# A change to a kernel

A Trainium2 kernel in raw Bass. Each change is traced through the code before it is run; then its result is given, and at the end why.

## The inputs

From the reference program:

~~~python
D_MODEL = 1024
BATCH = 1
SEQ = 256
DEPTH = 2
CHUNK = 64
MEM_LEN = 256
EPS = 1e-6
ROPE_THETA = 10000.0
MIX_WIDTH = D_MODEL // 2
A_HEAD_DIM = 64
A_HEADS = MIX_WIDTH // A_HEAD_DIM
A_KV_HEADS = A_HEADS // 4
A_WINDOW = 128
A_WIN_CHUNKS = A_WINDOW // CHUNK
B_BLOCK = 128
B_GROUPS = 4
B_GROUP_DIM = MIX_WIDTH // B_GROUPS
C_GROUPS = 8
C_CONV = 3
N_BRANCH = 3
X_HEADS = 4
X_HEAD_DIM = D_MODEL // X_HEADS
N_GROUPS = 4
EXPERTS_PER_GROUP = 8
N_EXPERTS = N_GROUPS * EXPERTS_PER_GROUP
TOP_K = 2
EXPERT_FF = D_MODEL // 2
MOE_BLOCK = 128
IN_WIDTHS = (A_HEADS * A_HEAD_DIM, A_KV_HEADS * A_HEAD_DIM, A_KV_HEADS * A_HEAD_DIM,
             MIX_WIDTH, MIX_WIDTH, MIX_WIDTH, MIX_WIDTH, MIX_WIDTH, N_BRANCH * D_MODEL)
IN_TOTAL = (A_HEADS + 2 * A_KV_HEADS) * A_HEAD_DIM + 5 * MIX_WIDTH + N_BRANCH * D_MODEL
kernel_name = 'hybrid_chunk_causal_swa_gmlp_shortconv_hmoe'
_drawn_inputs = setup_inputs
def setup_inputs(seed: int = 0) -> dict:
    key = jax.random.key(seed)
    ks = jax.random.split(key, 27)
    L, D = DEPTH, D_MODEL
    def nrm(k, shape, scale):
        return jax.random.normal(k, shape, jnp.float32) * scale
    return {
        'x': nrm(ks[0], (BATCH, SEQ, D), 1.0),
        'mem': nrm(ks[1], (BATCH, MEM_LEN, D), 1.0),
        'positions': jnp.broadcast_to(jnp.arange(SEQ, dtype=jnp.int32), (BATCH, SEQ)),
        'mix_norm': 1.0 + nrm(ks[2], (L, D), 0.05),
        'w_in': nrm(ks[3], (L, D, IN_TOTAL), D ** -0.5),
        'b_gate': nrm(ks[4], (L, N_BRANCH * D), 0.1),
        'attn_sinks': nrm(ks[5], (L, A_HEADS), 0.5),
        'gmlp_ln_g': 1.0 + nrm(ks[6], (L, MIX_WIDTH), 0.05),
        'gmlp_ln_b': nrm(ks[7], (L, MIX_WIDTH), 0.02),
        'gmlp_w_s': nrm(ks[8], (L, B_GROUPS, B_BLOCK, B_BLOCK), B_BLOCK ** -0.5),
        'gmlp_b_s': 1.0 + nrm(ks[9], (L, B_GROUPS, B_BLOCK), 0.1),
        'conv_w': nrm(ks[10], (L, C_CONV, MIX_WIDTH), C_CONV ** -0.5),
        'w_branch': nrm(ks[11], (L, N_BRANCH, MIX_WIDTH, D), MIX_WIDTH ** -0.5),
        'w_out': nrm(ks[12], (L, D, D), D ** -0.5),
        'xattn_norm': 1.0 + nrm(ks[13], (L, D), 0.05),
        'mem_norm': 1.0 + nrm(ks[14], (L, D), 0.05),
        'w_xq': nrm(ks[15], (L, D, D), D ** -0.5),
        'w_xkv': nrm(ks[16], (L, D, 2 * D), D ** -0.5),
        'w_xo': nrm(ks[17], (L, D, D), D ** -0.5),
        'ffn_norm': 1.0 + nrm(ks[18], (L, D), 0.05),
        'w_router_group': nrm(ks[19], (L, D, N_GROUPS), D ** -0.5),
        'b_router_group': nrm(ks[20], (L, N_GROUPS), 0.01),
        'w_router_expert': nrm(ks[21], (L, D, N_EXPERTS), D ** -0.5),
        'b_router_expert': nrm(ks[22], (L, N_EXPERTS), 0.01),
        'w_expert_in': nrm(ks[23], (L, N_EXPERTS, D, 2 * EXPERT_FF), D ** -0.5),
        'w_expert_out': nrm(ks[24], (L, N_EXPERTS, EXPERT_FF, D), EXPERT_FF ** -0.5),
        'final_norm': 1.0 + nrm(ks[25], (D,), 0.05),
    }
def setup_inputs(seed=0):
    import zlib
    import numpy as np
    out = dict(_drawn_inputs(seed))
    spreads = {}
    factors = {'attn_sinks': 8.0,
     'xattn_norm': 3.108,
     'mem_norm': 3.115,
     'b_router_expert': 2.929,
     'b_router_group': 3.493}
    for name, (base, spread) in spreads.items():
        noise = np.random.default_rng([zlib.crc32(name.encode()), seed]).standard_normal(out[name].shape)
        drawn = base * np.exp(spread * noise) if base else spread * noise
        out[name] = __import__('jax').numpy.asarray(drawn.astype(out[name].dtype))
    for name, factor in factors.items():
        out[name] = (out[name] * factor).astype(out[name].dtype)
    return out
~~~

## The kernel

This version passes the check below. Parts that the changes do not touch are left out, as marked.

~~~python
from contextlib import ExitStack
import numpy as np
import concourse.bass as bass
from concourse import mybir
F32 = mybir.dt.float32
F32R = mybir.dt.float32r
I32 = mybir.dt.int32
ALU = mybir.AluOpType
ACT = mybir.ActivationFunctionType
AX = mybir.AxisListType
P = 128
D = 1024
T = 256
L = 2
KC = D // P
TB = T // P
MW = 512
# ... lines 18 to 25 left out
R = 6
UNIT = 4096
# ... lines 28 to 34 left out
ROW_MN, ROW_MIX, ROW_GATE, ROW_CONV, ROW_XN, ROW_FF = 0, 8, 16, 40, 52, 60
ROWS = 68
# ... lines 37 to 43 left out
    for layer in range(L):
# ... lines 45 to 70 left out
    for layer in range(L):
# ... lines 72 to 106 left out
JOB = plan_jobs()
# ... lines 108 to 116 left out
def trunk(nc, A, out):
    with ExitStack() as ctx:
        def sb(name, shape, dt=F32):
            return ctx.enter_context(nc.sbuf_tensor(name, shape, dt))
        def sem(name):
            return ctx.enter_context(nc.semaphore(name))
# ... lines 123 to 125 left out
        ring, ring_at = placed("ring", [P, R, UNIT])
        xT = sb("xT", [P, KC, T])
        AW = 10640
        h_hi, hhi_at = placed("h_hi", [P, KC, T], F32R)
        w_hi, whi_at = placed("w_hi", [P, HI, UNIT // 2], F32R)
        hT, hT_at = placed("hT", [P, KC, T])
# ... lines 132 to 134 left out
        psum = ctx.enter_context(nc.psum_tensor("banks", [P, 8, 512], F32))
        cst = sb("cst", [P, C_END])
        ones = sb("ones", [P, P])
        cosT = sb("cosT", [P, T])
        sinT = sb("sinT", [P, T])
        vec = sb("vec", [P, L, ROWS])
# ... lines 141 to 159 left out
        zero = sb("zero", [P, P])
# ... lines 161 to 183 left out
        w_lo = over("w_lo", ring_at, 0, R, UNIT)
# ... lines 185 to 194 left out
        m_lo = over("m_lo", arena_at, 2048, KC, T)
        m_hi = over("m_hi", arena_at, 4480, KC, T)
# ... lines 197 to 215 left out
        vg = region(3456, TB, MW)
# ... lines 217 to 256 left out
        slot_loaded = [sem(f"slot_loaded{i}") for i in range(R)]
        spare_loaded = [sem(f"spare_loaded{i}") for i in range(4)]
        def expert_place(layer, n):
            first = n < R
            if R <= n < R + SPARE[layer]:
                return None, n - R
            u = FIRST_EXPERT[layer] + n - (0 if first else SPARE[layer])
            return u, u % R
        def extra_unit(layer):
            return FIRST_EXPERT[layer] + EXTRA_AT - SPARE[layer]
        def unit_at(layer, r):
# ... lines 268 to 274 stand in the diff
            "sig_ready", "sig_used", "merged_full", "merged_high", "merged_ready", "kv_made", "k_made",
            "rooted", "diag_ready", "mem_rstd_ready", "mhat_ready", "mhat_stored", "mhat_loaded", "m_high", "m_ready", "next_kv_loaded",
            "xsq_ready", "xsq_biased", "xrms_ready", "qx_ready", "qx_second", "xs_shifted", "xs_exped", "xprob_ready", "xprobT_ready", "o_high", "o_ready", "htok_high", "htok_ready", "gff_loaded", "wr_scaled", "ssq_ready", "ssq_biased", "rms_ready", "rstd_ready", "r_shift",
            "r_exp", "mask_ready", "order_ready", "second_chosen", "second_gathered", "extra_ready", "span_ready", "table_ready", "out_ready", "stored", "consts_ready", "raw_high", "raw_ready",
            "w_high", "w_split")}
        def moe_sems(tag):
            return {n: sem(f"{n}_{tag}") for n in (
# ... lines 282 to 289 left out
        def piece_view(tensor, layer, unit, half):
            kc = MC if unit.startswith("br") else KC
            n = 256 if unit == "kv" else 512
            if layer and unit in KV_UNITS:
                flat = (kv_weight_lo if tensor is w_lo else kv_weight)[:, 0:kc * n]
            else:
                flat = tensor[:, UNIT_NO[layer, unit] % R, 0:kc * n]
            return flat.rearrange("p (k n) -> p k n", k=kc)[:, :, half * 256:half * 256 + 256]
        def high_view(layer, unit, half):
            kc = MC if unit.startswith("br") else KC
            buffer = half if layer and unit in KV_UNITS else PIECE_NO[layer, unit, half] % HI
            return w_hi[:, buffer, 0:kc * 256].rearrange("p (k n) -> p k n", k=kc)
# ... lines 302 to 305 left out
        def job_begin(pe, layer, name, i=0):
            bank, _, before = JOB[layer, name, i]
            if before:
                pe.wait_ge(bank_free[bank], before)
            return psum[:, bank, :]
        def job_wait(eng, layer, name, i=0):
            bank, ready, _ = JOB[layer, name, i]
            eng.wait_ge(S["acc_ready"], ready)
            return psum[:, bank, :]
        def free(layer, name, i=0):
# ... lines 316 to 318 left out
        def _(sp):
            def cols(w, a, b):
                return w.rearrange("(k p) n -> p k n", p=P)[:, :, a:b]
            def source(layer, name):
                if name in ("q", "kv", "u", "vg", "cx", "cb", "cc"):
                    a = {"q": 0, "kv": 512, "u": 768, "vg": 1280, "cx": 1792, "cb": 2304, "cc": 2816}[name]
                    return cols(A["w_in"][layer], a, a + (256 if name == "kv" else 512))
                if name.startswith("gate"):
                    a = 3328 + int(name[4]) * D + int(name[5]) * 512
                    return cols(A["w_in"][layer], a, a + 512)
                if name.startswith("br"):
                    h = int(name[3])
                    return cols(A["w_branch"][layer, int(name[2])], h * 512, h * 512 + 512)
                w, a = {"wo": ("w_out", 0), "xk": ("w_xkv", 0), "xv": ("w_xkv", D), "xq": ("w_xq", 0),
                        "xo": ("w_xo", 0)}[name[:2]]
                a += int(name[2]) * 512
                return cols(A[w][layer], a, a + 512)
            def slot_is_free(u):
# ... lines 337 to 339 left out
                if before:
                    layer, name = before[0]
                    sp.wait_ge(S["acc_ready"], piece_job(layer, name, 0 if name == "kv" else 1)[1])
                else:
                    layer = max(i for i in range(L) if FIRST_EXPERT[i] <= u - R)
                    sp.wait_ge(S["units_used"], 3 * NE * layer + unit_at(layer, u - R - FIRST_EXPERT[layer]) + 1)
            def load_dense(layer, name):
                u = UNIT_NO[layer, name]
                src = source(layer, name)
                slot_is_free(u)
                _, kc, n = src.shape
# ... lines 351 to 358 stand in the diff
                            (A["xattn_norm"], ROW_XN), (A["ffn_norm"], ROW_FF)):
                rows = src.rearrange("l (r p) -> r l p", p=P)
                sp.dma_start(vecrows[at:at + rows.shape[0], :, :], rows).then_inc(S["rows_loaded"], 16)
            sp.dma_start(posrow[:, :], A["positions"].broadcast_to([P, T])).then_inc(S["rows_loaded"], 16)
            for name in KV_UNITS[2:]:
                load_dense(0, name)
            def router_loads(layer):
                sp.dma_start(wr[:, :, 0:NG], A["w_router_group"][layer].rearrange("(k p) n -> p k n", p=P)).then_inc(S["wr_loaded"], 16)
                sp.dma_start(wr[:, :, NG:], A["w_router_expert"][layer].rearrange("(k p) n -> p k n", p=P)).then_inc(S["wr_loaded"], 16)
            def gating_loads(layer):
                sp.dma_start(wsr[:, :, :], A["gmlp_w_s"][layer].rearrange("g i j -> i g j")).then_inc(S["ws_loaded"], 16)
                sp.dma_start(lnt[:, 0, :], A["gmlp_ln_g"][layer:layer + 1].broadcast_to([P, MW])).then_inc(S["ln_loaded"], 16)
                sp.dma_start(lnt[:, 1, :], A["gmlp_ln_b"][layer:layer + 1].broadcast_to([P, MW])).then_inc(S["ln_loaded"], 16)
                sp.dma_start(bs[0:1, :], A["gmlp_b_s"][layer].rearrange("g i -> (g i)").unsqueeze(0)).then_inc(S["ln_loaded"], 16)
            for layer in range(L):
                for name in MIX_UNITS[3:] if layer else MIX_UNITS:
                    if name == "u":
                        sp.dma_start(sinks[:, :, :], A["attn_sinks"].unsqueeze(0).broadcast_to([P, L, 8])).then_inc(S["small_loaded"], 16)
                        sp.dma_start(rbias[:, :, 0:NG], A["b_router_group"].unsqueeze(0).broadcast_to([P, L, NG])).then_inc(S["small_loaded"], 16)
                        sp.dma_start(rbias[:, :, NG:], A["b_router_expert"].unsqueeze(0).broadcast_to([P, L, NE])).then_inc(S["small_loaded"], 16)
                        for l in range(L):
# ... lines 380 to 396 stand in the diff
                    load_dense(layer, name)
                    if name == "wo1" and layer == L - 1:
                        sp.wait_ge(S["vn_ready"], L)
                        sp.dma_start(final_row, A["final_norm"].unsqueeze(0).broadcast_to([P, D])).then_inc(S["rows_loaded"], 16)
# ... lines 401 to 422 left out
                sp.wait_ge(S["acc_ready"], JOB[layer, "br21", 1][1])
                sp.wait_ge(S["merged_ready"], 4 * layer + 4)
                spare_load(0)
                for n in range(R):
                    if n == 4:
                        sp.wait_ge(S["acc_ready"], JOB[layer, "xpv", 3][1])
                        spare_load(3)
                    ring_unit(n)
                    if n == R - 1 and SPARE[layer] > 1:
                        sp.wait_ge(S["acc_ready"], piece_job(layer, "xo1", 1)[1])
# ... lines 433 to 438 left out
                def next_kv_load(j):
                    name = KV_UNITS[j]
                    if j:
                        sp.wait_ge(S["acc_ready"], piece_job(layer + 1, KV_UNITS[j - 1], 1)[1])
# ... lines 443 to 445 left out
                    sp.dma_start(kv_weight.rearrange("p (k n) -> p k n", k=KC), source(layer + 1, name)).then_inc(S["next_kv_loaded"], 16)
# ... lines 447 to 476 left out
        def _(pool):
            pool.memset(ones[:, :], 1.0).then_inc(S["pool_step"], 1)
        @block.scalar
        def _(act):
            steps = [0]
            def link(ins):
                steps[0] += 1
                ins.then_inc(S["act_step"], 1)
                act.wait_ge(S["act_step"], steps[0])
            def post(ins, stage):
                link(ins)
                act.sem_inc(S[stage], 1)
            split = [0]
            def split_to(layer, unit, half, ahead=2):
                while split[0] <= ahead_of(layer, unit, half, ahead):
                    n = split[0]
                    key = PIECES[n]
                    early = lambda piece: piece[0] > 0 and piece[1] in KV_UNITS
                    if early(key):
                        j = KV_UNITS.index(key[1])
                        act.wait_ge(S["next_kv_loaded"], 16 * (j + 1))
                        if j == 0:
                            act.wait_ge(S["units_used"], 3 * NE * (key[0] - 1) + R + 3)
                        else:
                            act.wait_ge(S["acc_ready"], piece_job(*PIECES[n - 2])[1])
                    else:
                        u = UNIT_NO[key[:2]]
                        act.wait_ge(slot_loaded[u % R], 16 * (u // R + 1))
                        if n >= HI:
                            before = PIECES[n - HI]
                            act.wait_ge(S["acc_ready"], piece_job(*((before[0], KV_UNITS[-1], 1) if early(before) else before))[1])
                    post(act.copy(high_view(*key), piece_view(ring, *key)), "w_high")
                    split[0] += 1
            act.dma_start(cst[:, 0:P], A["cst"][:, 0:P]).then_inc(S["ident_loaded"], 16)
            rows = A["mem_norm"].rearrange("l (r p) -> r l p", p=P)
            act.dma_start(vecrows[ROW_MN:ROW_MN + KC, :, :], rows).then_inc(S["mn_loaded"], 16)
            act.dma_start(cst[:, P:], A["cst"][:, P:]).then_inc(S["cst_loaded"], 16)
# ... lines 514 to 522 left out
            n_norm, n_full, n_x = [0], [0], [0]
            def token_roots(layer):
# ... lines 525 to 528 left out
                for tb in range(TB):
                    post(act.activation(rms_tok[:, tb:tb + 1], ssq[:, 2 + tb:3 + tb], ACT.Sqrt, bias=ssq_bias[:, tb:tb + 1],
                                        scale=1.0 / D), "rms_ready")
                n_x[0] += 1
            def x_squares():
                for i in range(4):
                    act.wait_ge(S["x_ready"], 4 * n_x[0] + i + 1)
                    post(act.activation(hT[:, 2 * i:2 * i + 2, :], xT[:, 2 * i:2 * i + 2, :], ACT.Square), "sq_ready")
                n_x[0] += 1
# ... lines 538 to 557 stand in the diff
                    post(act.activation(vx[:, tb, i * 256:i * 256 + 256], acc[:, tb, :], ACT.Copy,
                                        scale=mem_rstd_tok[:, tb:tb + 1]), "kv_made")
                act.sem_inc(free(0, "xv", i), 1)
            def token_squares(raw, sums, roots):
                for tb in range(TB):
# ... lines 563 to 580 stand in the diff
                act.wait_ge(S["m_ready"], 2 * i + 2)
                evac(0, "mem", i, mem_T[:, 2 * i:2 * i + 2, :], "mem_ready")
            split_to(0, "xk1", 1, ahead=0)
            act.wait_ge(S["x_loaded"], 16)
            token_squares(x_raw, x_ssq, x_rms)
            acc = job_wait(act, 0, "memnorm")
            post(act.copy(mem_rstd, acc[:, 0:T]), "mem_rstd_ready")
            act.sem_inc(free(0, "memnorm"), 1)
            split_to(0, "xv0", 0, ahead=0)
            for i in range(4):
                evac(0, "x", i, xT[:, 2 * i:2 * i + 2, :], "x_ready")
            n_x[0] += 1
            acc = job_wait(act, 0, "norm0")
# ... lines 594 to 613 stand in the diff
                    for i in range(4):
                        act.wait_ge(S["x_ready"], 4 * n_x[0] + i + 1)
                        for k in (2 * i, 2 * i + 1):
                            link(act.activation(raw_hi[:, k, :], xT[:, k, :], ACT.Copy, scale=vec[:, layer, ROW_MIX + k:ROW_MIX + k + 1]))
                        act.sem_inc(S["raw_high"], 1)
                    x_squares()
                    x_root(layer, "norm0")
                    split_to(layer, "kv", 0, ahead=1)
                for i in range(2):
# ... lines 623 to 629 stand in the diff
                    acc = job_wait(act, layer, "rtok")
                    link(act.copy(mix_rstd_tok, acc[:, 0:2 * P].rearrange("p (t q) -> p t q", t=TB)[:, :, 0]))
                    act.sem_inc(free(layer, "rtok"), 1)
                    acc = job_wait(act, layer, "v").rearrange("p (t c) -> p t c", t=2)
                    for tb in range(TB):
                        link(act.activation(vtok[:, tb, :], acc[:, tb, P:], ACT.Copy, scale=mix_rstd_tok[:, tb:tb + 1]))
# ... lines 636 to 682 left out
                for h in range(2):
                    for i in range(3):
                        for j in range(2):
                            split_to(layer, f"gate{i}{h}", j)
                            if (i, h, j) == (2, 1, 0):
                                act.wait_ge(S["acc_ready"], JOB[layer, "br01", 1][1])
# ... lines 689 to 709 left out
                for i in range(4):
# ... lines 711 to 715 left out
                    act.sem_inc(S["h_high"], 1)
# ... lines 717 to 723 left out
                for tb in range(TB):
                    post(act.activation(xrms[:, tb:tb + 1], xsq[:, 2 + tb:3 + tb], ACT.Sqrt, bias=xsq_bias[:, tb:tb + 1],
                                        scale=1.0 / D), "xrms_ready")
# ... lines 727 to 774 left out
                def next_kv(n):
                    if n == KV_CAST_IN[0] - 1:
                        act.wait_ge(S["mhat_loaded"], 16)
                        act.wait_ge(S["units_used"], 3 * NE * layer + R + 3)
# ... lines 779 to 787 left out
                def experts(Q, turn, ne, n0, after=lambda e: None, banks=GATHER, second=0):
                    for k in range(KC):
                        act.wait_ge(Q["gathered"], turn * 4 + (k // 2 + 1))
                        act.activation(xTe[:, k, 0:ne * SL], psum[:, banks[k // 2], k % 2 * T:k % 2 * T + ne * SL], ACT.Copy,
                                       scale=gff[:, layer, k:k + 1]).then_inc(Q["xe_ready"], 1)
                    for e in range(ne + second):
                        act.wait_ge(Q["gu_ready"], n0 + (e + 1))
                        act.activation(sg, psum[:, 4, (e % 2) * T:(e % 2) * T + P], ACT.Silu).then_inc(Q["silu_ready"], 1)
                        act.wait_ge(Q["swt_turned"], n0 + (e + 1))
                        act.copy(swt, psum[:, 7, 0:T]).then_inc(Q["swt_ready"], 1)
# ... lines 798 to 814 left out
            for j in range(4):
                acc = two(job_wait(act, L - 1, "moe", j))
# ... lines 817 to 830 left out
        def _(dve):
            steps = [0]
            def link(ins):
                steps[0] += 1
                ins.then_inc(S["dve_step"], 1)
                dve.wait_ge(S["dve_step"], steps[0])
            def post(ins, stage):
                link(ins)
                dve.sem_inc(S[stage], 1)
            split = [0]
            def split_to(layer, unit, half, ahead=2):
                while split[0] <= ahead_of(layer, unit, half, ahead):
                    key = PIECES[split[0]]
                    dve.wait_ge(S["w_high"], split[0] + 1)
                    post(dve.tensor_tensor(piece_view(w_lo, *key), piece_view(ring, *key), high_view(*key).bitcast(F32),
                                           ALU.subtract), "w_split")
                    split[0] += 1
# ... lines 848 to 859 left out
            def norm(col, layer, split_low, invert=True, between=None):
# ... lines 861 to 866 left out
                for i in range(5):
                    for k in (2 * i, 2 * i + 1) if i < 4 else ():
                        ins = dve.scalar_tensor_tensor(hT[:, k, :], xT[:, k, :], vec[:, layer, col + k:col + k + 1], rstd,
                                                       ALU.mult, ALU.mult)
                        if k % 2:
                            post(ins, "h_full")
                    if i == 2 and between:
                        split_to(layer, *between, ahead=0)
                    if split_low and i:
                        n_high[0] += 1
# ... lines 877 to 896 stand in the diff
                                       ALU.mult), "k_made")
                dve.sem_inc(free(0, "xk", i), 1)
            def token_diag(n, tok, roots, diag):
                dve.wait_ge(S["rooted"], n)
# ... lines 901 to 904 left out
            def angle_rows():
                dve.wait_ge(S["rows_loaded"], 16 * 6)
                dve.wait_ge(S["cst_loaded"], 16)
                link(dve.tensor_copy(ang, posrow[:, :]))
                link(dve.tensor_scalar(ang, ang, inv, None, ALU.mult))
            def angle_table(dst, ahead):
                C1, C2 = 6.28125, 0.0019350051879882812
                C3 = 2 * np.pi - C1 - C2
                link(dve.tensor_scalar(turns_f, ang, 1.0 / (2 * np.pi), ahead, ALU.mult, ALU.add))
                link(dve.tensor_copy(posrow[:, :], turns_f))
                link(dve.tensor_copy(turns_f, posrow[:, :]))
                link(dve.scalar_tensor_tensor(dst, turns_f, -C1, ang, ALU.mult, ALU.add))
                link(dve.scalar_tensor_tensor(dst, turns_f, -C2, dst, ALU.mult, ALU.add))
                link(dve.scalar_tensor_tensor(dst, turns_f, -C3, dst, ALU.mult, ALU.add))
                if ahead:
                    link(dve.tensor_scalar(dst, dst, np.pi / 2, None, ALU.add))
                link(dve.tensor_scalar(turns_f, dst, float(np.pi), -2 * np.pi, ALU.is_gt, ALU.mult))
                link(dve.tensor_tensor(dst, dst, turns_f, ALU.add))
                link(dve.tensor_scalar(turns_f, dst, -float(np.pi), 2 * np.pi, ALU.is_lt, ALU.mult))
                link(dve.tensor_tensor(dst, dst, turns_f, ALU.add))
                post(dve.tensor_scalar(dst, dst, 3.1415925, -3.1415925, ALU.min, ALU.max), "angles")
            acc = job_wait(dve, 0, "first")
# ... lines 927 to 943 stand in the diff
                post(dve.tensor_copy(vec[:, i, at:], acc[:, at:ROWS]), "vec_ready")
                dve.sem_inc(free(0, "vec", i), 1)
            split_to(0, "xk1", 1, ahead=0)
            token_diag(2, x_rstd_tok, x_rms, x_diag)
# ... lines 948 to 954 stand in the diff
            k_part(3)
            for i in range(4):
                dve.wait_ge(S["mem_ready"], i + 1)
                part = mem_T[:, 2 * i:2 * i + 2, :]
                post(dve.tensor_tensor(part, part, mem_rstd.unsqueeze(1).broadcast_to([P, 2, T]), ALU.mult), "mhat_ready")
# ... lines 960 to 963 left out
                dve.sem_inc(free(layer, name, i), 1)
            for layer in range(L):
                if layer:
# ... lines 967 to 984 stand in the diff
                sin2 = sinT[:, :].unsqueeze(1).broadcast_to([P, 2, T])
                tmp = two(stat[:, :])
                dve.wait_ge(S["rope_ready"], 2)
# ... lines 988 to 1010 left out
                dve.wait_ge(S["small_loaded"], 48)
# ... lines 1012 to 1112 left out
                def x_low(i):
                    n_high[0] += 1
                    dve.wait_ge(S["h_high"], n_high[0])
# ... lines 1116 to 1141 left out
                def scale(i):
# ... lines 1143 to 1207 left out
                def token_low(r):
                    half, pair = r // 2, r % 2
                    part = lambda v, tb: v[:, tb, r * T:(r + 1) * T].rearrange("t (k p) -> t k p", k=2)
                    for tb in range(TB):
                        dve.wait_ge(S["htok_high"], 4 * layer + 2 * half + tb + 1)
                        acc = job_wait(dve, layer, "htok", 2 * half + tb).rearrange("t (p k) -> t k p", k=4)
                        dve.scalar_tensor_tensor(part(htok_lo, tb), acc[:, 2 * pair:2 * pair + 2, :], rstd_tok[:, tb:tb + 1],
                                                 part(htok_hi, tb).bitcast(F32), ALU.mult, ALU.subtract).then_inc(S["htok_ready"], 1)
# ... lines 1216 to 1224 left out
                def experts(Q, turn, ne, n0, s0, build, weigh, after=lambda e: None, second=0):
# ... lines 1226 to 1236 left out
                    for e in range(ne + second):
                        dve.wait_ge(Q["silu_ready"], n0 + (e + 1))
                        dve.tensor_tensor(hh, sg, psum[:, 4, (e % 2) * T + P:(e % 2) * T + T], ALU.mult).then_inc(Q["hid_ready"], 1)
# ... lines 1240 to 1245 left out
                        dve.tensor_copy(ysb, psum[:, 5, 0:T]).then_inc(Q["y_copied"], 1)
# ... lines 1247 to 1265 left out
                def main_turn(turn, before=lambda: None, after=lambda e: None):
                    def build():
                        Q = main_sems
# ... lines 1269 to 1338 left out
                def table():
                    acc = job_wait(dve, layer, "table")
                    link(dve.tensor_copy(tabi[0:1, 0:33], acc[0:1, T:T + 33]))
                    dve.sem_inc(free(layer, "table"), 1)
# ... lines 1343 to 1352 left out
                def extra_turn():
                    count = dve.value_load(tabi[0:1, 32:33], min_val=0, max_val=XB)
                    with dve.If(count > 0):
                        with dve.Fori(0, count) as k:
                            e = dve.value_load(tabi[0:1, bass.ds(k, 1)], min_val=0, max_val=NE - 1)
                            b = dve.value_load(tabi[0:1, bass.ds(k + 16, 1)], min_val=0, max_val=7)
                            def build():
                                Q = extra_sems[layer]
# ... lines 1361 to 1363 left out
                            experts(extra_sems[layer], k, 1, k, k * 3, build, lambda _: wtok[:, :, bass.ds(e, 1)])
# ... lines 1365 to 1386 left out
            dve.wait_ge(S["rows_loaded"], 16 * 7)
            for j in (2, 3, 0, 1):
                acc = two(job_wait(dve, L - 1, "moe", j))
# ... lines 1390 to 1401 left out
        def _(pe):
            def done(ins):
                ins.then_inc(S["acc_ready"], 1)
# ... lines 1405 to 1414 left out
            def norm(layer, name):
                acc = job_begin(pe, layer, name)
                for i in range(4):
                    pe.wait_ge(S["sum_ready"], 4 * n_norm[0] + i + 1)
                    ins = pe.matmul(acc[:, 0:T], ones[:, :], hT[:, 2 * i, :], start=i == 0, stop=i == 3)
                done(ins)
                n_norm[0] += 1
            def piece(layer, unit, half):
                n = PIECE_NO[layer, unit, half]
                pe.wait_ge(S["w_split"], n + 1)
                return high_view(layer, unit, half), piece_view(w_lo, layer, unit, half)
            def three(acc, w, x, kc, stationary, moving, waits=None):
                for k in range(kc):
                    if waits and k % 2 == 0:
                        waits(k // 2)
                    passes = ((0, 0), (0, 1), (1, 0))
                    for n, (a, b) in enumerate(passes):
                        ins = pe.matmul(acc, stationary(a, k), moving(b, k), start=k == 0 and n == 0,
                                        stop=k == kc - 1 and n == 2)
                return ins
            def dense(layer, unit, job, x, kc=KC, i0=0, waits=None, halves=(0, 1)):
                for half in halves:
                    w = piece(layer, unit, half)
                    acc = job_begin(pe, layer, job, i0 + half)
                    for c in range(2):
                        ins = three(acc[:, c * T:(c + 1) * T], w, x, kc, lambda a, k: w[a][:, k, c * P:(c + 1) * P],
                                    lambda b, k: x[b][:, k, :], waits if half == 0 and c == 0 else None)
                    done(ins)
            LAST_PARTS = ((2, 0), (2, 1), (3, 0), (3, 1))
            BY_PARTS = ((0, 0), (1, 0), (0, 1), (1, 1)) + LAST_PARTS
# ... lines 1445 to 1454 stand in the diff
                            for n, (a, b) in enumerate(((0, 0), (0, 1), (1, 0))):
                                ins = pe.matmul(acc[half][:, c * T:(c + 1) * T], w[half][a][:, k, c * P:(c + 1) * P], x[b][:, k, :],
                                                start=c == 0 and k == 0 and n == 0, stop=k == KC - 1 and n == 2,
                                                skip_group_check=True)
                    if part == KC // 2 - 1:
                        done(ins)
            def dense_tokens(layer, unit, job, x, i0=0, halves=(0, 1)):
# ... lines 1462 to 1472 left out
            def m_part(layer):
                return lambda i: pe.wait_ge(S["m_ready"], KC * layer + 2 * i + 2)
            def token_norm(name, diag, n):
                acc = job_begin(pe, 0, name)
                for tb in range(TB):
# ... lines 1478 to 1501 stand in the diff
                acc = job_begin(pe, 0, "vec", layer)
                done(pe.transpose(acc[:, 0:ROWS], vecrows[:, layer, :], ident[0:ROWS, 0:ROWS]))
            pe.wait_ge(S["pool_step"], 1)
            token_norm("memnorm", mem_diag, 0)
            dense(0, "xk1", "xk", m, i0=2, halves=(0,))
            turn_in("x", x_raw, "x_loaded")
# ... lines 1508 to 1511 left out
            for layer in range(L):
# ... lines 1513 to 1526 left out
                if layer:
                    pe.wait_ge(S["h_full"], 4 * layer + 1)
# ... lines 1529 to 1537 left out
                dense(layer, "u", "u", h, waits=h_part if layer else None)
# ... lines 1539 to 1645 left out
                pe.wait_ge(S["k_made"], 4)
# ... lines 1647 to 1656 left out
                begun = {}, {}
                def output(*steps):
                    dense_by_parts(layer, "xo0", "xo", o, lambda i: pe.wait_ge(S["o_ready"], 4 * layer + i + 1), steps=steps, begun=begun)
# ... lines 1660 to 1698 left out
                def begin_sums():
                    pe.wait_ge(S["consts_ready"], 1)
# ... lines 1701 to 1708 left out
                pe.wait_ge(bank_free[0], JOB[layer, "moe", 0][2])
                pe.wait_ge(bank_free[1], JOB[layer, "moe", 1][2])
# ... lines 1711 to 1744 left out
                def next_kv(n):
                    if n in KV_PIECE_IN:
                        i = KV_PIECE_IN.index(n)
                        pe.wait_ge(S["m_ready"], KC * (layer + 2))
# ... lines 1749 to 1839 left out
                def main_turn(turn):
                    def unit(e, x):
# ... lines 1842 to 1858 left out
                def extra_turn():
# ... lines 1860 to 1864 left out
                    with pe.If(count > 0):
                        with pe.Fori(0, count) as k:
                            def unit(e, x):
# ... lines 1868 to 1885 left out
def constants():
# ... lines 1887 to 1890 left out
    for m in range(P):
        source = m + 32 if m % 64 < 32 else m - 32
        c[source, C_ROT + m] = c[(source + 64) % P, C_RSW + m] = -1.0 if m % 64 < 32 else 1.0
        c[(m + 64) % P, C_SWAP + m] = 1.0
    half = 32
# ... lines 1896 to 1916 left out
~~~

## The check

Each version is built for the chip and then run in the instruction-level simulator with its race detector on. The run must end, and the outputs must be finite and agree with the reference within bounds. A version can fail by a data race, a semaphore race, a deadlock, NaN or inf, wrong values, a read of memory that it has not written, or a refusal by the build. The simulator fills memory that was never written with NaN and refuses most reads of bytes that still belong to an earlier tile. The race detector takes semaphore waits and drains, with what follows from them, as order. Queue order serves between TensorE's matmuls and transposes, except in the row-tile case below; on another engine it does not order a compute instruction's write after an earlier compute instruction's read, whatever the distance. It also counts as data races, when nothing orders them, two engines on one PSUM bank and 32-partition quadrant, reads included; two matmuls from different row tiles of one tiling mode into one bank and quadrant; and two Pool instructions in which different Q7 cores both read or both write the same 16 partitions, the cores being counted from each operand's start partition. A wait on an engine's compute instruction covers its earlier compute instructions. Most reads of SBUF or PSUM bytes last written under another tensor's name are refused, padding included.

## Change 1, to the kernel above

~~~diff
--- before.py
+++ after.py
@@ -268,7 +268,7 @@
             return r if r < R else r + SPARE[layer]
         bank_free = [sem(f"bank_free{i}") for i in range(8)]
         S = {n: sem(n) for n in (
-            "acc_ready", "units_used", "act_step", "dve_step", "pool_step", "x_loaded", "mem_loaded", "cst_loaded", "small_loaded", "mn_loaded", "rows_loaded", "first_loaded", "ident_loaded", "first_high", "first_split",
+            "acc_ready", "units_used", "act_step", "dve_step", "pool_step", "x_loaded", "mem_loaded", "cst_loaded", "small_loaded", "mn_loaded", "rows_loaded", "first_loaded", "first_rest", "ident_loaded", "first_high", "first_split",
             "ws_loaded", "ln_loaded", "wr_loaded", "x_ready", "mem_ready", "sq_ready", "sum_ready", "std_ready", "h_full", "h_high", "h_ready",
             "vec_ready", "angles", "rope_ready", "qraw_ready", "qk_ready", "v_ready", "gelu_ready", "ln_std", "ln_var", "vn_ready",
             "ws_ready", "ws_masked", "s_shifted", "s_exped", "prob_ready", "probT_ready", "c_ready", "y_full", "y_high", "y_ready",
@@ -351,8 +351,9 @@
                 sp.dma_start(ring[:, u % R, 0:kc * n].rearrange("p (k n) -> p k n", k=kc), src).then_inc(slot_loaded[u % R], 16)
             sp.dma_start(mem_raw, A["mem"][0].rearrange("(t p) d -> p t d", p=P)).then_inc(S["mem_loaded"], 16)
             first = ring[:, 0, 0:KC * 512].rearrange("p (k n) -> p k n", k=KC)
-            sp.dma_start(first[:, 0:4, :], source(0, "xk0")[:, 0:4, :]).then_inc(S["first_loaded"], 16)
-            sp.dma_start(first[:, 4:8, :], source(0, "xk0")[:, 4:8, :]).then_inc(slot_loaded[0], 16)
+            sp.dma_start(first[:, 0:4, 0:256], source(0, "xk0")[:, 0:4, 0:256]).then_inc(S["first_loaded"], 16)
+            sp.dma_start(first[:, 4:8, 0:256], source(0, "xk0")[:, 4:8, 0:256]).then_inc(S["first_rest"], 16)
+            sp.dma_start(first[:, :, 256:], source(0, "xk0")[:, :, 256:]).then_inc(slot_loaded[0], 16)
             load_dense(0, KV_UNITS[1])
             sp.dma_start(x_raw, A["x"][0].rearrange("(t p) d -> p t d", p=P)).then_inc(S["x_loaded"], 16)
             for src, at in ((A["mix_norm"], ROW_MIX), (A["b_gate"], ROW_GATE), (A["conv_w"].rearrange("l k n -> l (k n)"), ROW_CONV),
@@ -380,17 +381,16 @@
                             sp.dma_start(gff[:, l, :].rearrange("p (h k) -> p h k", h=2),
                                          A["ffn_norm"][l].rearrange("(h p k) -> p h k", h=2, p=P)).then_inc(S["gff_loaded"], 16)
                         router_loads(0)
-                    if name == "vg":
-                        if layer:
-                            sp.wait_ge(S["acc_ready"], JOB[layer - 1, "moe", 3][1])
-                            router_loads(layer)
-                        else:
-                            sp.wait_ge(S["acc_ready"], JOB[0, "x", 3][1])
-                            sp.wait_ge(S["rooted"], 2)
-                            sp.wait_ge(S["k_made"], 4)
-                            sp.wait_ge(S["mhat_ready"], 4)
-                            sp.wait_ge(S["angles"], 2)
-                            gating_loads(0)
+                    if name == "vg" and layer:
+                        sp.wait_ge(S["acc_ready"], JOB[layer - 1, "moe", 3][1])
+                        router_loads(layer)
+                    if name == "gate00" and layer == 0:
+                        sp.wait_ge(S["acc_ready"], JOB[0, "x", 3][1])
+                        sp.wait_ge(S["rooted"], 2)
+                        sp.wait_ge(S["k_made"], 4)
+                        sp.wait_ge(S["mhat_ready"], 4)
+                        sp.wait_ge(S["angles"], 2)
+                        gating_loads(0)
                     if name == "cx" and layer:
                         sp.wait_ge(S["acc_ready"], JOB[layer, "v", 0][1])
                         gating_loads(layer)
@@ -538,20 +538,13 @@
             def x_root(layer, name):
                 root(n_norm[0], layer, name)
                 n_norm[0] += 1
-            def x_high():
-                for i in range(4):
-                    act.wait_ge(S["h_full"], 4 * n_full[0] + i + 1)
-                    post(act.copy(h_hi[:, 2 * i:2 * i + 2, :], hT[:, 2 * i:2 * i + 2, :]), "h_high")
-                n_full[0] += 1
-            def x_norm(layer, name, split_high):
-                x_squares()
-                x_root(layer, name)
-                if split_high:
-                    x_high()
+            def x_high(i):
+                act.wait_ge(S["h_full"], 4 * n_full[0] + i + 1)
+                post(act.copy(h_hi[:, 2 * i:2 * i + 2, :], hT[:, 2 * i:2 * i + 2, :]), "h_high")
             def memory_high(layer, memory, high, chunks=range(KC)):
                 for k in chunks:
-                    post(act.activation(high[:, k, :], memory(k), ACT.Copy,
-                                        scale=vec[:, layer, ROW_MN + k:ROW_MN + k + 1]), "m_high")
+                    act.activation(high[:, k, :], memory(k), ACT.Copy,
+                                   scale=vec[:, layer, ROW_MN + k:ROW_MN + k + 1]).then_inc(S["m_high"], 1)
             def v_part(i):
                 acc = two(job_wait(act, 0, "xv", i))
                 for tb in range(TB):
@@ -563,18 +556,27 @@
                     link(act.activation(hT[:, 0:4, :].rearrange("p a b -> p (a b)"), raw[:, tb, :], ACT.Square,
                                         accum_out=sums[:, tb:tb + 1]))
                 post(act.activation(roots, sums, ACT.Sqrt, bias=small[:, 95:96], scale=1.0 / D), "rooted")
+            def first_cast(half, chunks):
+                act.copy(high_view(0, "xk0", half)[:, chunks, :], piece_view(ring, 0, "xk0", half)[:, chunks, :]).then_inc(S["first_high"], 1)
             act.wait_ge(S["consts_ready"], 2)
             link(act.activation(small[:, 58:59], small[:, 95:96], ACT.Sqrt))
             act.wait_ge(S["vec_ready"], 1)
             mem_part = lambda k: two(job_wait(act, 0, "mem", k // 2))[:, k % 2, :]
-            memory_high(0, mem_part, m_hi, range(0, 4))
+            memory_high(0, mem_part, m_hi, range(0, 2))
             act.wait_ge(S["first_loaded"], 16)
-            post(act.copy(high_view(0, "xk0", 0)[:, 0:4, :], piece_view(ring, 0, "xk0", 0)[:, 0:4, :]), "first_high")
+            first_cast(0, slice(0, 2))
+            first_cast(0, slice(2, 4))
+            memory_high(0, mem_part, m_hi, range(2, 4))
+            act.wait_ge(S["first_rest"], 16)
+            first_cast(0, slice(4, 6))
+            first_cast(0, slice(6, 8))
             memory_high(0, mem_part, m_hi, range(4, 8))
             act.wait_ge(slot_loaded[0], 16)
-            post(act.copy(high_view(0, "xk0", 0)[:, 4:8, :], piece_view(ring, 0, "xk0", 0)[:, 4:8, :]), "w_high")
-            split[0] = 1
-            split_to(0, "xk0", 1, ahead=0)
+            first_cast(1, slice(0, 4))
+            first_cast(1, slice(4, 8))
+            act.wait_ge(S["first_high"], 6)
+            act.sem_inc(S["w_high"], 2)
+            split[0] = 2
             token_squares(mem_raw, mem_ssq, mem_rms)
             split_to(0, "xk1", 0, ahead=0)
             for i in range(4):
@@ -594,20 +596,19 @@
             post(act.copy(rstd, acc[:, 0:T]), "std_ready")
             act.sem_inc(free(0, "norm0"), 1)
             split_to(0, "xv0", 1, ahead=0)
-            for n, table in enumerate((sinT, cosT)):
-                act.wait_ge(S["angles"], n + 1)
-                post(act.activation(table[:, :], table[:, :], ACT.Sin), "rope_ready")
             split_to(0, "xv1", 0, ahead=0)
-            x_high()
+            x_high(0)
             split_to(0, "xv1", 1, ahead=0)
+            x_high(1)
+            x_high(2)
+            split_to(0, "q", 0, ahead=0)
+            x_high(3)
+            n_full[0] += 1
             act.wait_ge(S["mhat_ready"], 4)
             act.dma_start(mhat_dram, mem_T.rearrange("p a b -> p (a b)")).then_inc(S["mhat_stored"], 16)
-            v_part(0)
-            split_to(0, "q", 0, ahead=0)
-            v_part(1)
             split_to(0, "q", 1, ahead=0)
-            v_part(2)
-            v_part(3)
+            for i in range(4):
+                v_part(i)
             for layer in range(L):
                 if layer:
                     split_to(layer, "q", 0)
@@ -623,7 +624,13 @@
                     split_to(layer, "q", i)
                     evac(layer, "q", i, qraw[:, 2 * i:2 * i + 2, :], "qraw_ready")
                 if layer:
-                    x_high()
+                    for i in range(4):
+                        x_high(i)
+                    n_full[0] += 1
+                else:
+                    for n, table in enumerate((sinT, cosT)):
+                        act.wait_ge(S["angles"], n + 1)
+                        post(act.activation(table[:, :], table[:, :], ACT.Sin), "rope_ready")
                 split_to(layer, "kv", 0)
                 evac(layer, "k", 0, kraw[:, 0, :], "qraw_ready", view=lambda a: a[:, 0:T])
                 if layer:
@@ -877,20 +884,15 @@
                         dve.wait_ge(S["h_high"], n_high[0])
                         part = slice(2 * i - 2, 2 * i)
                         post(dve.tensor_tensor(h_lo[:, part, :], hT[:, part, :], h_hi[:, part, :].bitcast(F32), ALU.subtract), "h_ready")
-            def memory_low(layer, memory, high, low):
-                for k in range(KC):
-                    dve.wait_ge(S["m_high"], KC * layer + k // 2 * 2 + 2)
-                    post(dve.scalar_tensor_tensor(low[:, k, :], memory(k), vec[:, layer, ROW_MN + k:ROW_MN + k + 1],
-                                                  high[:, k, :].bitcast(F32), ALU.mult, ALU.subtract), "m_ready")
             def memory_low(layer, memory, high, low, chunks=range(KC)):
                 for k in chunks:
                     dve.wait_ge(S["m_high"], KC * layer + k // 2 * 2 + 2)
-                    post(dve.scalar_tensor_tensor(low[:, k, :], memory(k), vec[:, layer, ROW_MN + k:ROW_MN + k + 1],
-                                                  high[:, k, :].bitcast(F32), ALU.mult, ALU.subtract), "m_ready")
-            def first_low(chunks, high, made):
-                dve.wait_ge(S[high], 1)
-                post(dve.tensor_tensor(piece_view(w_lo, 0, "xk0", 0)[:, chunks, :], piece_view(ring, 0, "xk0", 0)[:, chunks, :],
-                                       high_view(0, "xk0", 0)[:, chunks, :].bitcast(F32), ALU.subtract), made)
+                    dve.scalar_tensor_tensor(low[:, k, :], memory(k), vec[:, layer, ROW_MN + k:ROW_MN + k + 1],
+                                             high[:, k, :].bitcast(F32), ALU.mult, ALU.subtract).then_inc(S["m_ready"], 1)
+            def first_low(n, half, chunks):
+                dve.wait_ge(S["first_high"], n)
+                dve.tensor_tensor(piece_view(w_lo, 0, "xk0", half)[:, chunks, :], piece_view(ring, 0, "xk0", half)[:, chunks, :],
+                                  high_view(0, "xk0", half)[:, chunks, :].bitcast(F32), ALU.subtract).then_inc(S["first_split"], 1)
             def k_part(i):
                 acc = two(job_wait(dve, 0, "xk", i))
                 post(dve.tensor_tensor(kxT[:, 2 * i:2 * i + 2, :], acc, mem_rstd.unsqueeze(1).broadcast_to([P, 2, T]),
@@ -927,17 +929,21 @@
             post(dve.tensor_copy(vec[:, 0, 0:KC], acc[:, 0:KC]), "vec_ready")
             dve.sem_inc(free(0, "first"), 1)
             mem_part = lambda k: two(job_wait(dve, 0, "mem", k // 2))[:, k % 2, :]
-            memory_low(0, mem_part, m_hi, m_lo, range(0, 4))
-            first_low(slice(0, 4), "first_high", "first_split")
+            memory_low(0, mem_part, m_hi, m_lo, range(0, 2))
+            first_low(1, 0, slice(0, 2))
+            first_low(2, 0, slice(2, 4))
+            memory_low(0, mem_part, m_hi, m_lo, range(2, 4))
+            first_low(3, 0, slice(4, 6))
             memory_low(0, mem_part, m_hi, m_lo, range(4, 6))
-            first_low(slice(4, 8), "w_high", "w_split")
-            split[0] = 1
+            first_low(4, 0, slice(6, 8))
             memory_low(0, mem_part, m_hi, m_lo, range(6, 8))
-            split_to(0, "xk0", 1, ahead=0)
+            first_low(5, 1, slice(0, 4))
+            first_low(6, 1, slice(4, 8))
+            dve.wait_ge(S["first_split"], 6)
+            dve.sem_inc(S["w_split"], 2)
+            split[0] = 2
             token_diag(1, mem_rstd_tok, mem_rms, mem_diag)
             split_to(0, "xk1", 0, ahead=0)
-            angle_rows()
-            angle_table(sinT[:, :], 0.0)
             for i in range(L):
                 acc = job_wait(dve, 0, "vec", i)
                 at = KC if i == 0 else 0
@@ -948,7 +954,6 @@
             dve.wait_ge(S["mem_rstd_ready"], 1)
             k_part(0)
             k_part(1)
-            angle_table(cosT[:, :], 0.25)
             split_to(0, "xv0", 0, ahead=0)
             k_part(2)
             split_to(0, "xv0", 1, ahead=0)
@@ -967,18 +972,20 @@
                     split_to(layer, "kv", 0, ahead=0)
                 if layer == 0:
                     split_to(0, "xv1", 0, ahead=0)
-                norm(ROW_MIX, layer, True, layer > 0, ("u", 0) if layer else None)
-                if layer == 0:
-                    split_to(0, "xv1", 1, ahead=0)
-                else:
+                norm(ROW_MIX, layer, True, layer > 0, ("u", 0) if layer else ("xv1", 1))
+                if layer:
                     link(dve.tensor_tensor(cosT[:, :], cosT[:, :], rstd, ALU.mult))
                     link(dve.tensor_tensor(sinT[:, :], sinT[:, :], rstd, ALU.mult))
                 split_to(layer, "q", 0)
                 split_to(layer, "q", 1)
                 if layer == 0:
+                    angle_rows()
+                    angle_table(sinT[:, :], 0.0)
                     dve.wait_ge(S["mhat_stored"], 16)
                 link(dve.memset(kbd[:, :, :, :], 0.0))
                 split_to(layer, "kv", 0)
+                if layer == 0:
+                    angle_table(cosT[:, :], 0.25)
                 split_to(layer, "u", 0)
                 split_to(layer, "u", 1)
                 cos2 = cosT[:, :].unsqueeze(1).broadcast_to([P, 2, T])
@@ -1445,10 +1452,11 @@
             def dense_by_parts(layer, unit, job, x, waits, i0=0, steps=BY_PARTS, begun=None):
                 w, acc = begun or ({}, {})
                 for part, half in steps:
-                    if half == 0:
+                    if half == steps[0][1]:
                         waits(part)
                     if part == 0:
-                        w[half] = piece(layer, unit, half)
+                        if half not in w:
+                            w[half] = piece(layer, unit, half)
                         acc[half] = job_begin(pe, layer, job, i0 + half)
                     for c in range(2):
                         for k in (2 * part, 2 * part + 1):
@@ -1478,24 +1486,26 @@
                     pe.wait_ge(S["diag_ready"], n + tb + 1)
                     ins = pe.matmul(acc[:, tb * P:(tb + 1) * P], ones[:, :], diag[:, tb * P:(tb + 1) * P], start=True, stop=True)
                 done(ins)
+            def idle_turns(n):
+                for _ in range(n):
+                    pe.matmul(psum[:, 7, 0:P], zero[:, :], zero[:, :], start=True, stop=True)
             def first_part(i):
                 pe.wait_ge(S["m_ready"], 2 * i + 2)
-                if i == 2:
-                    pe.wait_ge(S["w_split"], 1)
+                pe.wait_ge(S["first_split"], i + 1)
+            def second_part(i):
+                pe.wait_ge(S["first_split"], 5 + i // 2)
             pe.sem_inc(main_sems["sel_used"], 1)
+            pe.wait_ge(S["consts_ready"], 1)
+            idle_turns(11)
             pe.wait_ge(S["ident_loaded"], 16)
             pe.wait_ge(S["mn_loaded"], 16)
             acc = job_begin(pe, 0, "first")
             done(pe.transpose(acc[:, 0:KC], vecrows[0:KC, 0, :], ident[0:KC, 0:KC]))
             turn_in("mem", mem_raw, "mem_loaded")
-            pe.wait_ge(S["first_split"], 1)
-            w = high_view(0, "xk0", 0), piece_view(w_lo, 0, "xk0", 0)
-            acc = job_begin(pe, 0, "xk", 0)
-            for c in range(2):
-                ins = three(acc[:, c * T:(c + 1) * T], w, m, KC, lambda a, k: w[a][:, k, c * P:(c + 1) * P],
-                            lambda b, k: m[b][:, k, :], first_part if c == 0 else None)
-            done(ins)
-            dense(0, "xk0", "xk", m, halves=(1,))
+            idle_turns(5)
+            for half, waits in ((0, first_part), (1, second_part)):
+                w = high_view(0, "xk0", half), piece_view(w_lo, 0, "xk0", half)
+                dense_by_parts(0, "xk0", "xk", m, waits, steps=tuple((i, half) for i in range(4)), begun=({half: w}, {}))
             pe.wait_ge(S["cst_loaded"], 16)
             pe.wait_ge(S["rows_loaded"], 16 * 6)
             for layer in range(L):
~~~

### Trace

1. The hunks in order.
 - S gains `first_rest`.
 - SP: `xk0` arrives by three DMAs into ring slot 0: rows 0:4 of columns 0:256, rows 4:8 of the same columns, then columns 256:512 (`slot_loaded[0]`).
 - SP: `gating_loads(0)` and its five waits move from before `vg` to before `gate00`.
 - ACT: `x_high` takes an index. `memory_high` drops its per-op wait. `first_cast` makes six casts of w_hi pieces 0 and 1, counted by `first_high`, then `w_high` += 2.
 - ACT: `x_high(0..3)` is interleaved with splits, and the `v_part` calls come later. The two Sin ops move from before the layer loop to after the layer-0 q evacuations.
 - DVE: `memory_low` and `first_low` drop their per-op waits. Six `first_low` calls count `first_split`, then `w_split` += 2.
 - DVE: the sin table moves after `split_to(layer, "q", 1)`, and the cos table after `split_to(layer, "kv", 0)`. `norm` splits `("xv1", 1)` inside.
 - PE: `dense_by_parts` accepts a ready `w`. `idle_turns` writes bank 7. `first_part` and `second_part` wait on `first_split`.

2. Does `slot_loaded[0]` keep its count? One DMA gives 16, as before, and unit 6 (slot 0) is awaited at 32. `first_loaded` and `first_rest` each go 0 to 16. Together the three DMAs cover 8 x 512 elements per partition. Closed.

3. Do the casts match the lows? ACT order is h0 0:2 (1), h0 2:4 (2), h0 4:6 (3), h0 6:8 (4), h1 0:4 (5), h1 4:8 (6). DVE waits 1, 2, 3, 4, 5, 6 for the same chunks. w_lo lies at `ring_at`, so each low overwrites raw weights. The cast that reads them has completed by that wait, and ACT completes in order under the check's rule. DVE's subtraction writes exactly the elements it reads. Cast 1 needs `first_loaded`, cast 3 `first_rest`, cast 5 `slot_loaded[0]`. Closed.

4. Are the dropped links safe? `memory_high` writes distinct k, and DVE waits `m_high` at 2, 2, 4, 4, 6, 6, 8, 8, so ACT has finished both reads of a mem bank before DVE reads it. The later mem_T evacuation waits `m_ready` at 2i+2. `w_high` += 2 comes after `first_high` 6, and `w_split` += 2 after `first_split` 6, so the sequencer increments follow completed work. Closed.

5. PE. For half 0, `steps[0][1]` is 0, so `first_part(i)` runs on every part: `m_ready` 2i+2 and `first_split` i+1. For half 1 it is 1, so `second_part` waits 5, 5, 6, 6; chunks 0:4 serve parts 0 and 1. For BY_PARTS `steps[0][1]` is 0, the old condition. With `begun=({half: w}, {})` the tuple is truthy and `w` is kept. c=0 and c=1 share a bank, with start only on the first matmul at c=0; the other columns find their bits clear and overwrite, as the Trainium skill's PSUM page states. Closed.

6. `idle_turns` writes bank 7 without `job_begin`. Could another engine be reading bank 7? At the first call, PE has produced nothing yet. At the second, it depends on which banks "first" and "mem" use, and the plan is left out. Which lines fill `zero` before `consts_ready` 1 is also left out. Open, not guessed at.

7. SP's moved waits. By the visible slot arithmetic q is unit 4, kv 5, u 6, vg 7, cx 8, cb 9, cc 10 and gate00 11. Everything up to cc is issued before the `angles` wait. cc needs the q job, which needs no gating load. So this wait alone forms no cycle if `angles` reaches 2.

8. The interleaved norm. DVE posts `h_full` 1 and 2, then waits `h_high` 1, which `x_high(0)` gives. At i=2 it posts `h_full` 3 and then waits for piece xv1,1, cast right after `x_high(0)`. `x_high(1)` and `x_high(2)` need `h_full` 2 and 3, already posted. The cast of q,0 needs its load and an earlier piece's job. `x_high(3)` needs `h_full` 4, posted at i=3 after `h_high` 2. No cycle.

9. Does `angles` reach 2? ACT in layer 0 runs `for i in range(2): split_to(layer, "q", i)` plus evac, then `act.wait_ge(S["angles"], n + 1)` for n = 0 and 1, and only then `split_to(layer, "kv", 0)`. DVE runs `split_to(layer, "q", 1)`, sin table (`angles` = 1), memset of kbd, `split_to(layer, "kv", 0)`, then `angle_table(cosT[:, :], 0.25)` (`angles` = 2).

10. Numbers. Pieces 0..7 are xk0, xk1, xv0, xv1. Then q0 = 8, q1 = 9, kv0 = 10 (one piece, since kv is 256 wide), u0 = 11, u1 = 12. With the default ahead=2, ACT's `split_to("q", 1)` casts through 11, so `w_high` = 12. DVE's `split_to("q", 1)` also ends at 11 and passes. DVE's `split_to("kv", 0)` goes through 12 and waits `w_high` >= 13.

11. Who raises `w_high` to 13? Only ACT's `split_to("kv", 0)`, placed after the wait for `angles` 2. ACT is held at `angles` >= 2, and DVE at `w_high` >= 13 ahead of the cos table. Each waits on the other.

12. Can the hidden `ahead_of` break this? Both engines call it with the same arguments. If it returns piece number plus ahead, kv0's bound is one above q1's for every ahead, even 0. Only a cap at exactly that point would help. Could kv precede q in PIECES? Layer 1's `split_to(layer, "q", 0)` followed by `split_to(layer, "kv", 0, ahead=1)`, with DVE then taking `("u", 0)`, fits q0, q1, kv, u0; with kv first, the ahead=1 call would do nothing. The order stands.

13. Can another engine free them? PE only consumes pieces, and neither wait is on PE or SP. Before the change both tables were finished by DVE ahead of the layer loop, so ACT's wait held nobody.

14. Remaining place: `ang`, `turns_f` and `posrow` now live into the q and kv phase. Their regions are left out, so an overlap cannot be shown or excluded.

15. Ranking: the ACT/DVE cycle in layer 0 arises on every schedule. Bank 7 and the angle scratch are only possible faults resting on unseen lines. The forecast is a hang, with ACT waiting for the second angle table and DVE for the cast of u's second half.

Verdict before the run: it deadlocks (chance of passing: 6 in 100).

### Result

The version deadlocked.

~~~text
DeadlockException: Deadlock detected!
simulate(): machine quiescent with 7 timeline(s) still parked — deadlock:
  Core 0: DVE waits for ACT, ACT waits for DVE.
  The program has branches, so an instruction said to be still to come may never run.
  Core 0: DVE is stuck at I-4312 (TensorTensor, kernel.py:852): w_high (Sem214) is 12 and must be >= 13. ACT I-2104 (EventSemaphore, just before kernel.py:517) would add 1, but comes 4 instructions after I-2097, where ACT is stuck; 101 more instructions would add to it.
  Core 0: ACT is stuck at I-2097 (Activation, kernel.py:633): angles (Sem146) is 1 and must be >= 2. DVE I-4339 (EventSemaphore, just before kernel.py:852) would add 1, but comes 14 instructions after I-4312, where DVE is stuck.
  Core 0: SP is stuck at I-115 (DMACopy, kernel.py:370): angles (Sem146) is 1 and must be >= 2. DVE I-4339 (EventSemaphore, just before kernel.py:852) would add 1, but comes 14 instructions after I-4312, where DVE is stuck.
  Core 0: PE is stuck at I-7838 (EventSemaphore, just before kernel.py:1439): w_split (Sem215) is 12 and must be >= 13. DVE I-4314 (EventSemaphore, just before kernel.py:915) would add 1, but comes 1 instruction after I-4312, where DVE is stuck; 101 more instructions would add to it.
  Core 0: PL is stuck at I-18047 (EventSemaphore, just after kernel.py:478): barrier_Pool_Activation_PE_DVE_SP_gather (Sem96) is 0 and must be >= 4. DVE I-18042 (Drain, just after kernel.py:1407) would add 1, but comes 1511 instructions after I-4312, where DVE is stuck; 3 more instructions would add to it.
~~~

## Trying a fix

Steps 9 to 11 found this fault: DVE holds at `w_high` 12 of 13, ACT at `angles` 1 of 2. A repair must post the second table before DVE's kv split. Placing it beside the sine table also keeps the angle scratch ahead of `kbd`'s memset and ACT's `kraw` evacuation.

~~~diff
--- before.py
+++ after.py
@@ -982,9 +982,8 @@
                     angle_rows()
                     angle_table(sinT[:, :], 0.0)
+                    angle_table(cosT[:, :], 0.25)
                     dve.wait_ge(S["mhat_stored"], 16)
                 link(dve.memset(kbd[:, :, :, :], 0.0))
                 split_to(layer, "kv", 0)
-                if layer == 0:
-                    angle_table(cosT[:, :], 0.25)
                 split_to(layer, "u", 0)
                 split_to(layer, "u", 1)
~~~

`angles` reaches 2 with only pieces through 11 cast, which ACT has done before its wait; ACT then casts piece 12 and DVE's kv split passes. Counts stay the same, and SP's wait before `gate00` ends too. The remaining risks are angle scratch that shares bytes with q-phase buffers, and the idle matmuls in bank 7. Neither is visible, so some doubt stays. Chance of passing: 77 in 100.

The patched version passed the check.

The pass confirms that no engine is left waiting and that the moved cosine table computes correctly; the patched version was not run on a chip. The patch cures the fault. It gives up the placement of the cosine table behind DVE's kv split, which now waits for it. "A repair must post the second table before DVE's kv split" is too strong for the cycle alone: ACT's Sin loop could instead follow its own `split_to(layer, "kv", 0)`. That order was not run, and it would leave the cosine table's scratch, whose regions are left out, behind the `kbd` memset.

## Why change 1 failed

The rule comes from the code: an in-order engine cannot give an increment that sits behind its own unmet wait, so two engines whose increments sit behind each other's waits both stop. In the kernel before the change, DVE made both tables before the layer loop, and ACT's Sin ops also preceded it. The chip would hang too: the Trainium skill's page on debugging hangs lists unsatisfiable semaphore waits as a cause.

The trace in hindsight. Steps 9 to 11 decided it, and they hold. Step 12 inferred the order of PIECES and the form of the hidden `ahead_of`; the counts in the message bear it out. Step 7's unit order was also inferred, partly from left-out lines, and SP did stop at the moved `angles` wait, as a follower. The doubts of step 6, bank 7 and `zero` under `idle_turns`, stand unchanged in the patched version, and the check does not object to them there. For step 14's angle scratch, the pass covers the patched order, in which both tables precede the `kbd` memset.

To carry over. When work that raises a semaphore is moved behind a wait on one engine, or its waiter is moved ahead of the work that ends that wait on the other, check that each increment can come before the other's wait. For look-ahead splits, count the furthest piece each call reaches and compare it with what the other engine has posted before its own wait.
